# A change to a kernel

A Trainium2 kernel in raw Bass. Each change is traced through the code before it is run; then its result is given, and at the end why.

## The inputs

From the reference program:

~~~python
D_MODEL = 2048
BATCH = 1
SEQ = 256
DEPTH = 1
CHUNK = 64
HEAD_DIM = 128
SWA_Q_HEADS = 8
SWA_KV_HEADS = 2
WINDOW = 128
WINDOW_CHUNKS = WINDOW // CHUNK
SB_HEADS = 8
SB_BLOCK = 128
DN_HEADS = 8
DN_CONV = 4
SWA_Q_W = SWA_Q_HEADS * HEAD_DIM
SWA_KV_W = SWA_KV_HEADS * HEAD_DIM
SB_W = SB_HEADS * HEAD_DIM
DN_W = DN_HEADS * HEAD_DIM
IN_WIDTHS = (SWA_Q_W, SWA_KV_W, SWA_KV_W,
             SB_W, SB_W, SB_W,
             3 * DN_W, DN_HEADS, DN_HEADS, DN_W,
             D_MODEL, D_MODEL, D_MODEL)
N_IN = sum(IN_WIDTHS)
N_GROUPS = 4
EXPERTS_PER_GROUP = 8
N_EXPERTS = N_GROUPS * EXPERTS_PER_GROUP
TOP_K = 2
D_EXPERT = 512
MOE_BLOCK = 128
PLE_DIM = 256
kernel_name = "hybrid_swa_stickbreak_gdn_hiermoe"
~~~

The reference program's inputs, by name, type and shape:

~~~text
x: float32 [1, 256, 2048]
p: float32 [1, 1, 256, 256]
mix_norm: float32 [1, 2048]
w_in: float32 [1, 2048, 14864]
swa_q_norm: float32 [1, 128]
swa_k_norm: float32 [1, 128]
swa_sinks: float32 [1, 8]
sb_q_norm: float32 [1, 128]
sb_k_norm: float32 [1, 128]
dn_conv: float32 [1, 4, 3072]
dn_a_log: float32 [1, 8]
dn_dt_bias: float32 [1, 8]
dn_out_norm: float32 [1, 128]
w_branch_a: float32 [1, 1024, 2048]
w_branch_b: float32 [1, 1024, 2048]
w_branch_c: float32 [1, 1024, 2048]
w_out: float32 [1, 2048, 2048]
ffn_norm: float32 [1, 2048]
w_group: float32 [1, 2048, 4]
b_group: float32 [1, 4]
w_router: float32 [1, 2048, 32]
b_router: float32 [1, 32]
w_e_gate: float32 [1, 32, 2048, 512]
w_e_up: float32 [1, 32, 2048, 512]
w_e_down: float32 [1, 32, 512, 2048]
ple_norm: float32 [1, 2048]
w_ple_gate: float32 [1, 2048, 2048]
w_ple_proj: float32 [1, 256, 2048]
~~~

## The kernel

This version passes the check below. Parts that the changes do not touch are left out, as marked.

~~~python
import concourse.bass as bass
from concourse import mybir
from contextlib import ExitStack
F32 = mybir.dt.float32
F32R = mybir.dt.float32r
I32 = mybir.dt.int32
ALU = mybir.AluOpType
ACT = mybir.ActivationFunctionType
AX = mybir.AxisListType
ds = bass.ds
P = 128
D = 2048
KT = D // P
S = 256
TT = S // P
CH = 64
NCH = S // CH
NH = 8
# ... lines 19 to 21 left out
GATE = 8720
N_IN = GATE + 3 * D
NE, NG, EPG = 32, 4, 8
# ... lines 25 to 28 left out
HS = P ** -0.5
EPS = 1e-6
BIG = 1e30
F_NGC, F_BETA, F_BEG, F_KD, F_SINK, F_EGL, F_CONV = 0, 2, 4, 6, 8, 9, 13
NF = 25
# ... lines 34 to 39 stand in the diff
    ctx = ExitStack()
    with ctx:
        def sb(name, shape, dt=F32):
            return ctx.enter_context(nc.sbuf_tensor(name, shape, dt))
        sems = {}
        base = {name: (group, i) for group, names in (
            ("pool_step", ("iota", "ident", "consts")),
            ("pe_step", ("rows_bc", "abT", "ab_tok", "ksw_ss", "vT", "gc", "logits", "counts", "slots", "pT_mm")),
            ("act_step", ("x_rms", "abT_sb", "ksw_sq", "ksw_rt", "v_raw", "vt_sw", "ab_sp", "gc_exp", "egl", "x1_rms", "gexps",
                          "x3_rms")),
            ("dve_step", ("eps", "rb", "kT_sw", "ab_v", "g", "gc_sb", "maxes", "chosen", "windows", "jobs", "sel",
# ... lines 51 to 64 stand in the diff
                sems[name] = ctx.enter_context(nc.semaphore(name))
            return sems[name]
        def event(name, n):
            name, before = base.get(name, (name, 0))
            return sem(name), n + before
        ring_at = -(-nc.sbuf_base // 32) * 32
        ring = sb("ring", [P, 24576])
        x_tok_at = -(-nc.sbuf_base // 32) * 32
        x_tok = sb("x_tok", [P, TT, D])
        xnT_at = -(-nc.sbuf_base // 32) * 32
        xnT = sb("xnT", [P, KT, S])
        mo_at = -(-nc.sbuf_base // 32) * 32
# ... lines 77 to 83 stand in the diff
        nBb = hp[:, 2048:4096].rearrange("p (h s) -> p h s", h=NH)
        slot = [ring[:, 2048 * s:2048 * s + 2048].rearrange("p (t n) -> p t n", t=KT) for s in range(8)]
        arenas = [[ring, 16384, 24576], [mo, 0, 4096]]
        def tmp(n):
            for a in arenas:
# ... lines 89 to 94 left out
        za, sp, am, smx, pT = (tmp(384) for _ in range(5))
# ... lines 96 to 107 left out
        sm = sb("sm", [P, 16])
        head = sb("head", [P, NF, NH])
# ... lines 110 to 117 left out
        ident, ones, nones, negL, upper, capdn, nmask, cumc, sufc = (
            sb(n, [P, P]) for n in ("ident", "ones", "nones", "negL", "upper", "capdn", "nmask", "cumc", "sufc"))
# ... lines 120 to 133 left out
        tail = mo[:, KT * (NSLOT + WIN):10240]
# ... lines 135 to 138 left out
        ysb = raw_dn[:, :, :].rearrange("p a b -> p (a b)")[:, 0:512]
        pple = xnT[:, :, :].rearrange("p t s -> p (t s)").rearrange("p (t n) -> p t n", t=TT)
        h_tok = hp[:, :].rearrange("p (t k c) -> p t k c", t=TT, k=KT)
        x_n = hp[:, :].rearrange("p (t n) -> p t n", t=TT)
# ... lines 143 to 149 stand in the diff
        wl = [nc.alloc_sbuf_tensor_at(f"wl{p}", [P, KT, P], F32R, offset=ring_at + 8192 * p) for p in range(PAIRS)]
        h_hi = nc.alloc_sbuf_tensor_at("h_hi", [P, TT, KT, P], F32R, offset=xnT_at)
        h_lo = nc.alloc_sbuf_tensor_at("h_lo", [P, TT, KT, P], F32R, offset=hp_at)
        sel = nc.alloc_sbuf_tensor_at("sel", [P, TT, NSLOT], F32R, offset=mo_at + 4 * KT * (NSLOT + WIN))
        x3h = nc.alloc_sbuf_tensor_at("x3h", [P, KT, S], F32R, offset=mo_at + 4 * 4096)
        x3l = nc.alloc_sbuf_tensor_at("x3l", [P, KT, S], F32R, offset=hp_at)
# ... lines 156 to 169 stand in the diff
        bank = [ctx.enter_context(nc.psum_tensor(f"bank{i}", [P, 512], F32)) for i in range(8)]
        ab_psum = bank[6][:, 64:96].rearrange("p (t n) -> p t n", t=TT)
        w_in_v = w_in.rearrange("a (t p) n -> p (a t) n", p=P)
        w_br_v = [w.rearrange("a (t p) n -> p (a t) n", p=P) for w in (w_branch_a, w_branch_b, w_branch_c)]
        w_out_v = w_out.rearrange("a (t p) n -> p (a t) n", p=P)
# ... lines 175 to 185 left out
        def _(sp):
            sp.dma_start(x_tok[:], x.rearrange("a (t p) n -> p (a t) n", p=P)).then_inc(sem("x_in"), 16)
            sp.dma_start(ng[:], mix_norm.rearrange("a (t p) -> p (a t)", p=P)).then_inc(sem("ng_in"), 16)
            for s, c in enumerate((SWK, SWK + P)):
                sp.dma_start(slot[s], w_in_v[:, :, c:c + P]).then_inc(sem(f"full{s}"), 16)
            small = [(abw[:], w_in_v[:, :, DNAB:DNAB + 16]),
# ... lines 192 to 203 left out
            for i, (to, of) in enumerate(small):
                sp.dma_start(to, of).then_inc(sem("small_in"), 16)
            assert len(small) == SMALL
            for s, c in enumerate((SWV, SWV + P)):
                sp.dma_start(slot[2 + s], w_in_v[:, :, c:c + P]).then_inc(sem(f"full{2 + s}"), 16)
            for s in range(8):
                sp.wait_ge(*event("tile_mm", s + 1))
                sp.dma_start(slot[s % PAIRS], w_in_v[:, :, ds(tile_cols(s, 0), P)]).then_inc(sem(f"full{s % PAIRS}"), 16)
            with sp.Fori(1, NH) as h:
                for s in range(8):
# ... lines 214 to 249 stand in the diff
                sp.dma_start(pin[:, j, :], p.rearrange("l a (t p) n -> p (l a t) n", p=P)[:, j, :]).then_inc(sem("p_in"), 16)
            sp.dma_start(wpp[:], wpp_v).then_inc(sem("p_in"), 16)
            with sp.Fori(1, NE) as e:
                for i in range(6):
# ... lines 254 to 261 left out
            for j in range(NPL):
                for t in range(TT):
                    sp.wait_ge(*event("result", 2 * j + t + 1))
                    sp.dma_start(out_v[:, t, j * PN:j * PN + PN], x_tok[:, t, j * PN:j * PN + PN])\
# ... lines 266 to 268 left out
        def _(pool):
            sel_ = pool.affine_select
            pool.iota(ioi, pattern=[[1, NSLOT + WIN]], base=0, channel_multiplier=0)
            pool.memset(ident[:], 0.0)
# ... lines 273 to 277 left out
            pool.drain()
            pool.tensor_copy(iota[:], ioi).then_inc(sem("iota"), 1)
            sel_(out=ident[:], in_=ident[:], compare_op=ALU.not_equal, fill=1.0, base=0, pattern=[[-1, P]],
                 channel_multiplier=1).then_inc(sem("ident"), 1)
            sel_(out=negL[:], in_=nones[:], compare_op=ALU.is_ge, fill=0.0, base=0, pattern=[[-1, P]], channel_multiplier=1)
            sel_(out=upper[:], in_=ones[:], compare_op=ALU.is_gt, fill=0.0, base=0, pattern=[[1, P]], channel_multiplier=-1)
            for b in (0, 2):
                sel_(out=capsb[:, b, :], in_=capsb[:, b, :], compare_op=ALU.is_gt, fill=-BIG, base=0,
                     pattern=[[1, P]], channel_multiplier=-1)
            sel_(out=capdn[:], in_=capdn[:], compare_op=ALU.is_ge, fill=-BIG, base=0, pattern=[[1, P]], channel_multiplier=-1)
            sel_(out=nmask[:], in_=nones[:], compare_op=ALU.is_gt, fill=0.0, base=0, pattern=[[1, P]], channel_multiplier=-1)
            sel_(out=cumc[:], in_=ones[:], compare_op=ALU.is_ge, fill=0.0, base=0, pattern=[[1, P]], channel_multiplier=-1)
            sel_(out=sufc[:], in_=ones[:], compare_op=ALU.is_gt, fill=0.0, base=0, pattern=[[-1, P]], channel_multiplier=1)
            pool.drain()
# ... lines 292 to 294 left out
            pool.drain()
            pool.memset(sufc[CH:P, 0:CH], 0.0)
            pool.memset(masksw[CH:P, 1, CH:P], -BIG)
            pool.drain()
            pool.memset(masksw[0:CH, 0, CH:P], -BIG)
            pool.memset(masksw[0:CH, 2, CH:P], -BIG)
            pool.drain()
            pool.memset(masksw[:, 1, 0:CH], -BIG)
            pool.tensor_scalar(desc[:, 0:NG], iota[:, 0:NG], -1.0, float(NG), ALU.mult, ALU.add)
            pool.tensor_scalar(desc[:, NG:NG + NE], iota[:, 0:NE], -1.0, float(NE), ALU.mult, ALU.add)
            pool.tensor_scalar(thr[:], iota[0:NE, 0:8], float(WIN), float(WIN), ALU.mult, ALU.add)
            pool.drain().then_inc(sem("consts"), 1)
            def lo(p, t):
                pool.wait_ge(*event("w_hi", t + 1))
                pool.tensor_tensor(wl[p][:], slot[p], wh[p][:], ALU.subtract).then_inc(sem("w_lo"), 1)
            lo(0, 0)
            for i in range(8):
                t, k = i // 4, 4 * (i % 4)
                pool.wait_ge(*event("x_hi", i + 1))
                pool.tensor_tensor(xl[:, k:k + 4, t * P:t * P + P], xnT[:, k:k + 4, t * P:t * P + P],
                                   xh[:, k:k + 4, t * P:t * P + P], ALU.subtract).then_inc(sem("x_lo"), 1)
            lo(1, 1)
            pool.wait_ge(*event("small_in", 16 * SMALL))
            pool.tensor_copy(abh[:], abw)
            pool.drain()
            pool.tensor_tensor(abl[:], abw, abh[:], ALU.subtract).then_inc(sem("ab_parts"), 1)
            lo(2, 2)
            lo(3, 3)
            for s in range(8):
                lo(s % PAIRS, PRO + s)
# ... lines 325 to 336 stand in the diff
                    .then_inc(sem("h_lo"), 1)
            def ple_lo(j):
                pool.wait_ge(*event("p_hi", j + 1))
                pool.tensor_tensor(pll[j % 4][:], pl_slot[j % 4], plh[j % 2][:], ALU.subtract).then_inc(sem("p_lo"), 1)
            ple_lo(0)
            ple_lo(1)
            for i in range(8):
                t, k = i // 4, 4 * (i % 4)
                pool.wait_ge(*event("x3_hi", i + 1))
                pool.tensor_tensor(x3l[:, k:k + 4, t * P:t * P + P], x3T[:, k:k + 4, t * P:t * P + P],
                                   x3h[:, k:k + 4, t * P:t * P + P], ALU.subtract).then_inc(sem("x3_lo"), 1)
# ... lines 348 to 350 left out
        def _(pe):
            mm = pe.matmul
            pe.wait_ge(*event("ident", 1))
            def transposes(src, ready, evac, base):
                for i in range(8):
                    t, k = i // 4, 4 * (i % 4)
                    if i % 4 == 0:
                        pe.wait_ge(*event(ready, base // 4 + t + 1))
                    if i >= 4:
                        pe.wait_ge(*event(evac, base + i - 3))
                    for j in range(4):
                        m = pe.transpose(bank[2 + i % 4][:, j * P:j * P + P], src(t, k + j), ident[:])
                    m.then_inc(sem(evac + "_in"), 1)
            transposes(lambda t, k: x_n[:, t, k * P:k * P + P], "x_n", "xnT", 0)
            def tile(to, p, t, part=0, parts=1):
                steps = [(wh[p], x_, k) for k in range(KT) for x_ in (xh, xl)] + [(wl[p], xh, k) for k in range(KT)]
                n = len(steps) // parts
                if part == 0:
                    pe.wait_ge(*event("w_hi", t + 1))
                for i in range(part * n, part * n + n):
                    w_, x_, k = steps[i]
                    if i == 2 * KT:
                        pe.wait_ge(*event("w_lo", t + 1))
                    m = mm(to, w_[:, k, :], x_[:, k, :], start=(i == 0), stop=(i == len(steps) - 1))
                return m
            pe.wait_ge(*event("x_lo", 8))
            for g in range(2):
                tile(bank[0][:, g * S:g * S + S], g, g).then_inc(sem("tile_mm"), 1)
# ... lines 379 to 382 left out
            for i, (w_, x_) in enumerate(((abh, xh), (abh, xl), (abl, xh))):
                for k in range(KT):
                    m = mm(bank[7][0:16, 0:S], w_[:, k, :], x_[:, k, :], start=(i + k == 0), stop=(i == 2 and k == KT - 1))
# ... lines 386 to 391 left out
            for g in range(2):
                tile(bank[1][:, g * S:g * S + S], 2 + g, 2 + g).then_inc(sem("tile_mm"), 1)
# ... lines 394 to 408 left out
            def dense(h, q):
                s = q // 4
                if q % 4 == 0 and not (isinstance(h, int) and 8 * h + s < 2):
                    pe.wait_ge(*event("raw", 8 * h + s - 1))
                m = tile(bank[s % 2][:, 0:S], s % PAIRS, 8 * h + s + PRO, q % 4, 4)
                if q % 4 == 3:
                    m.then_inc(sem("tile_mm"), 1)
            def mix(m, n, dense):
# ... lines 417 to 505 left out
                for c in range(NCH):
                    t, r0 = c // 2, CH * (c % 2)
                    r = slice(r0, r0 + CH)
                    cc = slice(c * CH, c * CH + CH)
# ... lines 510 to 530 left out
                pe.wait_ge(*event("dn_osq", n))
                mm(bank[2][:, 0:S], ones[:], sq_dn[:, 0:S], start=True, stop=True).then_inc(sem("dn_oss"), 1)
            pe.wait_ge(*event("kT_sw", 1))
            pe.wait_ge(*event("v_raw", 1))
            for q in range(32):
# ... lines 536 to 578 stand in the diff
                for k in range(KT):
                    m = mm(bank[6][:, t * 36:t * 36 + 36], xnT[:, k, t * P:t * P + P], wr[:, k, :],
                           start=(k == 0), stop=(k == KT - 1))
            m.then_inc(sem("logits"), 1)
            pe.wait_ge(*event("chosen", 1))
# ... lines 584 to 595 left out
            mm(bank[2][:, 64:96], nwb, ident[0:NE, 0:NE], start=True, stop=True).then_inc(sem("slots"), 1)
# ... lines 597 to 612 left out
            def window(v, full, last):
                pe.wait_ge(*event("xw", v))
                pe.wait_ge(*event("hidden", v))
                for i, b in ((0, 0), (1, 0), (2, 1), (3, 1)):
                    pe.wait_ge(*event(f"mfull{i}", full))
                    for k in range(8):
                        for j in range(4):
# ... lines 620 to 622 left out
                            if last and i == 2 and k == 0 and j == 0:
# ... lines 624 to 637 left out
                pe.transpose(bank[2][:, S:S + P], hh, ident[:]).then_inc(sem("hT_mm"), 1)
                pe.wait_ge(*event("hidT", v))
                for i in range(2):
                    pe.wait_ge(*event(f"mfull{4 + i}", full))
# ... lines 642 to 650 left out
            def expert(e, e1):
                more = pe.value_load(jobs[0:1, 0, ds(e, 1)], min_val=0, max_val=7)
# ... lines 653 to 660 left out
            more = pe.value_load(jobs[0:1, 0, NE - 1:NE], min_val=0, max_val=7)
            w0 = pe.value_load(jobs[0:1, 1, NE - 1:NE], min_val=0, max_val=64)
            for t in range(TT):
                combine(w0 + more + 2, t).then_inc(sem("c_mm"), 1)
# ... lines 665 to 680 left out
            for i in range(NPL * TT):
                j, t = i // TT, i % TT
                b, rows_ = bank[4 + (i + 2) % 4][:, 0:PN], slice(t * P, t * P + P)
                if t == 0:
                    pe.wait_ge(*event("p_hi", j + 1))
# ... lines 686 to 691 left out
                if t == 0:
                    pe.wait_ge(*event("p_lo", j + 1))
# ... lines 694 to 703 left out
        def _(act):
            def f(out, in_, func, **kw):
                return act.activation(out, in_, func, **kw)
            def load_exp_ln():
                act.add_instruction(mybir.InstLoadActFuncSet(act_func_set_id=EXP_LN_SET, name=nc.get_next_instruction_name(),
                                                             engine=mybir.EngineType.Activation))
            def inverse_root(to, of, scale):
                f(to, of, ACT.Ln, scale=scale, bias=epsb[:, 0:1])
                act.drain()
                return f(to, to, ACT.Exp, scale=-0.5)
            load_exp_ln()
            def mean_squares(ready):
                for t in range(TT):
                    f(dump, x_tok[:, t, :], ACT.Square, accum_out=rs2[:, t:t + 1])
                    act.drain()
                inverse_root(rs2[:, 4:6], rs2[:, 0:2], 1.0 / D).then_inc(sem(ready), 1)
            act.wait_ge(*event("x_in", 16))
            act.wait_ge(*event("eps", 1))
            mean_squares("x_rms")
            def hi(h, s):
                p, before = s % PAIRS, 0 if isinstance(h, int) and h < 0 else 1 + 2 * h + s // PAIRS
                act.wait_ge(*event(f"full{p}", 16 * (before + 1)))
                f(wh[p][:], slot[p], ACT.Copy).then_inc(sem("w_hi"), 1)
            hi(-1, 0)
            hi(-1, 1)
            for i in range(8):
                t, k = i // 4, 4 * (i % 4)
                act.wait_ge(*event("xnT", i + 1))
                f(xh[:, k:k + 4, t * P:t * P + P], xnT[:, k:k + 4, t * P:t * P + P], ACT.Copy).then_inc(sem("x_hi"), 1)
# ... lines 733 to 735 left out
            f(abT[0:16, :], bank[7][0:16, 0:S], ACT.Copy).then_inc(sem("abT_sb"), 1)
            act.wait_ge(*event("tile_mm", 2))
            f(sq_sb, bank[0][:], ACT.Square).then_inc(sem("ksw_sq"), 1)
# ... lines 739 to 742 left out
            act.wait_ge(*event("tile_mm", 4))
            f(sq_dn, bank[1][:], ACT.Copy).then_inc(sem("v_raw"), 1)
            act.wait_ge(*event("vT", 1))
            f(vt_sw, bank[3][:].rearrange("p (g n) -> p g n", g=2), ACT.Copy).then_inc(sem("vt_sw"), 1)
# ... lines 747 to 750 left out
            act.drain()
            f(gt[:, 1, :], gt[:, 1, :], ACT.Exp, scale=-1.0)
            act.drain()
# ... lines 754 to 758 left out
            for i in range(0, 8, 2):
# ... lines 760 to 762 left out
                act.drain().then_inc(sem("Gb"), 1)
            f(head[:, F_EGL:F_EGL + 4, :], Gb.rearrange("p h (c s) -> p c h s", c=NCH)[:, :, :, CH - 1], ACT.Exp)\
                .then_inc(sem("egl"), 1)
            def evacuate(s, h):
                to = (raw_dn[:, 0, 3:], raw_dn[:, 1, 3:], raw_dn[:, 2, 3:], raw_v, raw_sb[:, 0, :], raw_sb[:, 1, :],
                      raw_z, raw_sw)[s]
                act.wait_ge(*event("tile_mm", 8 * h + s + PRO + 1))
                f(to, bank[s % 2][:, 0:S], ACT.Copy).then_inc(sem("raw"), 1)
            def mix(n, evac, hi, sigmoid_conv):
                act.drain()
                f(sq_sb, raw_sb[:, :, :].rearrange("p a s -> p (a s)"), ACT.Square).then_inc(sem("sb_sq"), 1)
                act.wait_ge(*event("dn_silu", n))
                f(sq_dn, cv[:, 0:2 * S], ACT.Square).then_inc(sem("dn_sq"), 1)
                f(sq_sw, raw_sw, ACT.Square).then_inc(sem("sw_sq"), 1)
# ... lines 777 to 780 left out
                act.wait_ge(*event("head", n))
# ... lines 782 to 787 left out
                f(v_sb, bank[5][:, 0:S].rearrange("p (t n) -> p t n", t=TT), ACT.Copy).then_inc(sem("sb_v"), 1)
# ... lines 789 to 792 left out
                act.drain()
                f(za, za, ACT.Exp, scale=-1.0)
                act.drain()
# ... lines 796 to 798 left out
                f(eG, Gb[:, ds(n - 1, 1), :].rearrange("p a s -> p (a s)"), ACT.Exp).then_inc(sem("dn_eg"), 1)
# ... lines 800 to 810 left out
                f(smx[:, P:3 * P], smx[:, P:3 * P], ACT.Exp, bias=sm[:, 3:4], accum_out=sm[:, 5:6])
                f(sm[:, 6:8], sm[:, 2:4], ACT.Exp, bias=hs[:, F_SINK:F_SINK + 1]).then_inc(sem("sw_exp"), 1)
# ... lines 813 to 816 left out
                f(pm, bank[7][:, 0:S], ACT.Copy).then_inc(sem("dn_roundp"), 1)
                act.wait_ge(*event("sw_prT", n))
                f(pT, bank[4][:, 0:384], ACT.Copy).then_inc(sem("sw_pT"), 1)
                hi(5)
                for r in range(5):
                    act.wait_ge(*event("dn_sqr", 6 * n - 5 + r))
                    f(pm, bank[7][:, 0:S], ACT.Copy).then_inc(sem("dn_roundp"), 1)
                    if r == 0:
                        act.wait_ge(*event("sw_av", n))
                        f(outs[:, 0, ds(n - 1, 1), :].rearrange("p a s -> p (a s)"), bank[5][:, 0:S], ACT.Copy)\
                            .then_inc(sem("sw_out"), 1)
                    if r == 3:
                        hi(6)
                    if r == 4:
                        f(ez, raw_z, ACT.Sigmoid).then_inc(sem("z_sig"), 1)
                        sigmoid_conv()
                    if r == 2:
                        evac(3)
                        act.wait_ge(*event("sb_av", n))
                        f(outs[:, 1, ds(n - 1, 1), :].rearrange("p a s -> p (a s)"), bank[5][:, S:2 * S], ACT.Copy)\
                            .then_inc(sem("sb_out"), 1)
                act.wait_ge(*event("dn_w", n))
                f(nwT, bank[7][:, 0:S], ACT.Copy, scale=-1.0).then_inc(sem("dn_nw"), 1)
                evac(4)
                hi(7)
                evac(5)
                hi(8)
# ... lines 844 to 846 left out
                f(sq_dn[:, 0:S], bank[4][:, 0:S], ACT.Square).then_inc(sem("dn_osq"), 1)
                hi(9)
# ... lines 849 to 851 left out
            def conv_sig(n):
                act.wait_ge(*event("dn_conv", n))
                f(ex, cv, ACT.Sigmoid).then_inc(sem("dn_sig"), 1)
            for s in range(8):
                hi(0, s + 2)
                evacuate(s, 0)
                if s == 5:
# ... lines 859 to 887 stand in the diff
            inverse_root(rs2[:, 4:6], rs2[:, 0:2], 1.0 / D).then_inc(sem("x1_rms"), 1)
            act.wait_ge(*event("logits", 1))
            for t in range(TT):
                f(h_hi[:, t, :, :], h_tok[:, t, :, :], ACT.Copy).then_inc(sem("h_hi"), 1)
            act.wait_ge(*event("maxes", 1))
            f(rsm[:, 8, :], rsm[:, 7, :], ACT.Exp)
            for t in range(TT):
                f(lg[:, t, 0:NG], lg[:, t, 0:NG], ACT.Exp, bias=rsm[:, 6, t:t + 1], accum_out=rsm[:, 9, t:t + 1])
            act.drain().then_inc(sem("gexps"), 1)
            for k in range(1, KT, 2):
                act.wait_ge(*event("gather_mm", k + 1))
                act.wait_ge(*event("gathered", k))
                f(xs[:, k, 0:NSLOT], bank[2 + k % 4][:], ACT.Copy, scale=ngf[:, k:k + 1]).then_inc(sem("gathered"), 1)
            def window(v):
                act.wait_ge(*event("gate_mm", v))
                f(eg, bank[0][:, 0:P], ACT.Sigmoid).then_inc(sem("gate_sig"), 1)
                act.wait_ge(*event("swT_mm", v))
                f(swT, bank[2][:, 0:S].rearrange("p (t n) -> p t n", t=TT), ACT.Copy).then_inc(sem("swT"), 1)
                act.wait_ge(*event("hT_mm", v))
                f(hT, bank[2][:, S:S + P], ACT.Copy).then_inc(sem("hidT"), 1)
                act.wait_ge(*event("y_mm", v))
                f(ysb, bank[3][:], ACT.Copy).then_inc(sem("y"), 1)
            act.wait_ge(*event("jobs", 1))
            with act.Fori(0, NE) as e:
                more = act.value_load(jobs[0:1, 0, ds(e, 1)], min_val=0, max_val=7)
                w0 = act.value_load(jobs[0:1, 1, ds(e, 1)], min_val=0, max_val=64)
                with act.Fori(0, more + 1) as w:
                    window(w0 + w + 1)
                act.drain().then_inc(sem("mused5"), 1)
            def ple_hi(j):
                act.wait_ge(*event(f"plfull{j % 4}", 16 * (j // 4 + 1)))
                f(plh[j % 2][:], pl_slot[j % 4], ACT.Copy).then_inc(sem("p_hi"), 1)
            ple_hi(0)
            ple_hi(1)
            load_exp_ln()
            act.wait_ge(*event("x2_all", 1))
            mean_squares("x3_rms")
            for i in range(8):
                t, k = i // 4, 4 * (i % 4)
                act.wait_ge(*event("x3T", i + 1))
                f(x3h[:, k:k + 4, t * P:t * P + P], x3T[:, k:k + 4, t * P:t * P + P], ACT.Copy).then_inc(sem("x3_hi"), 1)
            for i in range(NPL * TT):
# ... lines 930 to 933 left out
                f(pe_e[i % 2], bank[4 + (i + 2) % 4][:, 0:PN], ACT.Sigmoid).then_inc(sem("ple_sig"), 1)
# ... lines 935 to 937 left out
        def _(dve):
            tt, ts, stt = dve.tensor_tensor, dve.tensor_scalar, dve.scalar_tensor_tensor
            def nxt():
                dve.drain()
# ... lines 942 to 951 left out
            for t in range(TT):
                ts(x_n[:, t, :], x_tok[:, t, :], rs2[:, 4 + t:5 + t], None, ALU.mult).then_inc(sem("x_n"), 1)
# ... lines 954 to 971 left out
            tt(g_(0), ab_psum[:, :, 0:8], bc(rb[:, 0:8].unsqueeze(1), [P, TT, 8]), ALU.add).then_inc(sem("ab_v"), 1)
# ... lines 973 to 994 left out
            for i in range(8):
# ... lines 996 to 998 left out
                if i >= 1:
                    j = i - 1
                    if j % 2 == 0:
                        dve.wait_ge(*event("Gb", j // 2 + 1))
                        dve.engine_nop().then_inc(sem("diag_bc"), 1)
# ... lines 1004 to 1010 left out
            dve.drain().then_inc(sem("head"), 1)
            def tap(j, n):
                if j == 0:
                    dve.wait_ge(*event("raw", 8 * n - 5))
# ... lines 1015 to 1027 left out
            def mix(n, next_tap, next_silu):
                one = ds(n - 1, 1)
                dve.drain()
# ... lines 1031 to 1058 left out
                ts(sm[:, 2:4], sm[:, 0:2], hs[:, F_SINK:F_SINK + 1], -1.0, ALU.max, ALU.mult).then_inc(sem("sw_max"), 1)
# ... lines 1060 to 1067 left out
                dve.tensor_copy(p4[:, :, 1, :], bc(ident[:].unsqueeze(1), [P, TT, P])).then_inc(sem("dn_round"), 1)
                dve.wait_ge(*event("dn_eg", n))
                tt(eG, eG, qk_dn[:, 0:S], ALU.mult).then_inc(sem("decays_used"), 1)
# ... lines 1071 to 1073 left out
                tt(sm[:, 8:10], sm[:, 4:6], sm[:, 6:8], ALU.add)
                nxt()
                dve.reciprocal(sm[:, 10:12], sm[:, 8:10])
                nxt()
                ts(smx[:, 0:P], smx[:, 0:P], sm[:, 10:11], None, ALU.mult)
                ts(smx[:, P:3 * P], smx[:, P:3 * P], sm[:, 11:12], None, ALU.mult).then_inc(sem("sw_pr"), 1)
                for r in range(6):
# ... lines 1081 to 1084 left out
                    i = tt(p4[:, :, 1, :], b6[:, :, 1, :], p4[:, :, 1, :], ALU.add)
# ... lines 1086 to 1091 left out
                for c in range(NCH):
                    t, r = c // 2, slice(CH * (c % 2), CH * (c % 2) + CH)
                    dve.wait_ge(*event("dn_v", 4 * n - 3 + c))
                    dve.tensor_copy(vn[r, t * P:t * P + P], bank[6][r, t * P:t * P + P]).then_inc(sem("dn_vn"), 1)
                    if c < NCH - 1:
# ... lines 1097 to 1099 left out
                        else:
                            i = stt(state, state, hs[:, F_EGL + c:F_EGL + c + 1], bank[7][:, S:S + P], ALU.mult, ALU.add)
# ... lines 1102 to 1105 left out
                stt(outs[:, 2, one, :].rearrange("p a s -> p (a s)"), bank[4][:, 0:S], gains[:, 4:5], r_dn[:, 0:S],
                    ALU.mult, ALU.mult).then_inc(sem("head"), 1)
            for j in range(4):
                tap(j, 1)
            silu(1)
# ... lines 1111 to 1137 stand in the diff
                   ALU.mult).then_inc(sem("h_tok"), 1)
            evac_T(xnT, "hT", ngf)
            dve.wait_ge(*event("logits", 1))
            R = lambda i: rsm[:, i, :]
            b8 = lambda i, w: bc(rsm[:, i, :].unsqueeze(2), [P, TT, w])
            lp = bank[6][:, 0:72].rearrange("p (t n) -> p t n", t=TT)
            tt(lg[:], lp, bc(rb[:, 24:60].unsqueeze(1), [P, TT, 36]), ALU.add)
# ... lines 1145 to 1158 left out
            ts(gm, g4, 1.0, BIG, ALU.subtract, ALU.mult)
# ... lines 1160 to 1165 left out
            for t in range(TT):
                e4 = el[:, t, :].rearrange("p (g e) -> p g e", g=NG)
                tt(e4, e4, bc(gm[:, t, :].unsqueeze(2), [P, NG, EPG]), ALU.add)
            nxt()
            def first_max(m, first, one_hot, scratch):
# ... lines 1171 to 1176 left out
                dve.tensor_reduce(R(first), scratch, AX.X, ALU.max)
                nxt()
                tt(one_hot, bc(desc[:, NG:].unsqueeze(1), [P, TT, NE]), b8(first, NE), ALU.is_equal)
# ... lines 1180 to 1182 left out
            stt(el, oh1, -3e38, el, ALU.mult, ALU.add)
            nxt()
            first_max(4, 5, oh2, rt[:, 5])
            tt(R(7), R(4), R(2), ALU.subtract).then_inc(sem("maxes"), 1)
            O = rt[:, 6]
            tt(O, oh1, oh2, ALU.add).then_inc(sem("chosen"), 1)
# ... lines 1189 to 1195 left out
            ts(nwb, bc(thr[:, 0:1], [NE, P]), 1.0, None, ALU.add).then_inc(sem("windows"), 1)
# ... lines 1197 to 1214 left out
            ts(jobs[0:1, 0, :], bank[2][0:1, 64:96], 1.0, None, ALU.subtract).then_inc(sem("jobs"), 1)
# ... lines 1216 to 1240 left out
            dve.drain().then_inc(sem("y"), 1)
            dve.engine_nop().then_inc(sem("hidden"), 1)
            dve.engine_nop().then_inc(sem("x2"), 1)
            def add(v, t):
# ... lines 1245 to 1249 left out
            def window(v, c):
                dve.tensor_copy(xw, xs[:, :, ds(c, WIN)]).then_inc(sem("xw"), 1)
# ... lines 1252 to 1262 left out
            with dve.Fori(0, NE) as e:
                more = dve.value_load(jobs[0:1, 0, ds(e, 1)], min_val=0, max_val=7)
# ... lines 1265 to 1272 left out
            more = dve.value_load(jobs[0:1, 0, NE - 1:NE], min_val=0, max_val=7)
# ... lines 1274 to 1276 left out
            dve.drain().then_inc(sem("x2_all"), 1)
# ... lines 1278 to 1286 left out
            for t in range(TT):
                ts(x3n[:, t, :], x_tok[:, t, :], rs2[:, 4 + t:5 + t], None, ALU.mult).then_inc(sem("x3n"), 1)
# ... lines 1289 to 1291 left out
            for i in range(NPL * TT):
# ... lines 1293 to 1297 left out
                tt(x_tok[:, t, c], x_tok[:, t, c], pe_e[i % 2], ALU.add).then_inc(sem("result"), 1)
# ... lines 1299 to 1316 left out
~~~

## The check

Each version is built for the chip and then run in the instruction-level simulator with its race detector on. The run must end, and the outputs must be finite and agree with the reference within bounds. A version can fail by a data race, a semaphore race, a deadlock, NaN or inf, wrong values, a read of memory that it has not written, or a refusal by the build. The simulator fills memory that was never written with NaN and refuses most reads of bytes that still belong to an earlier tile. The race detector takes semaphore waits and drains, with what follows from them, as order. Queue order serves between TensorE's matmuls and transposes, except in the row-tile case below; on another engine it does not order a compute instruction's write after an earlier compute instruction's read, whatever the distance. It also counts as data races, when nothing orders them, two engines on one PSUM bank and 32-partition quadrant, reads included; two matmuls from different row tiles of one tiling mode into one bank and quadrant; and two Pool instructions in which different Q7 cores both read or both write the same 16 partitions, the cores being counted from each operand's start partition. A wait on an engine's compute instruction covers its earlier compute instructions. Most reads of SBUF or PSUM bytes last written under another tensor's name are refused, padding included.

## Change 1, to the kernel above

~~~diff
--- before.py
+++ after.py
@@ -34,6 +34,14 @@
 SMALL = 19
 EXP_LN_SET = 6
 PAIRS, PRO = 4, 4
+NG_U, NU, POOL_UNITS = 72, 88, 8
+def gate_units(i):
+    return range(4) if i == 0 else range(6 * i - 2, 6 * i + 2)
+def branch_units(i):
+    return range(6 * i + 8, 6 * i + 10) if i < 11 else range(70, 72)
+def out_units(n):
+    return range(NG_U + 4 * n, NG_U + 4 * n + 4)
+TRANSPOSE_AT = (26, 44, 62, 73)
 def hybrid_trunk(nc, x, p, mix_norm, w_in, swa_q_norm, swa_k_norm, swa_sinks, sb_q_norm, sb_k_norm, dn_conv,
                  dn_a_log, dn_dt_bias, dn_out_norm, w_branch_a, w_branch_b, w_branch_c, w_out, ffn_norm, w_group,
                  b_group, w_router, b_router, w_e_gate, w_e_up, w_e_down, ple_norm, w_ple_gate, w_ple_proj, out):
@@ -51,14 +59,13 @@
                           "x2_all", "pT"))) for i, name in enumerate(names)}
         base.update(h_tok=("x_n", 2), x3n=("x_n", 4), hT=("xnT", 8), hT_in=("xnT_in", 8), x3T=("xnT", 16),
                     x3T_in=("xnT_in", 16))
-        for b in range(3):
-            base[f"gfull{b}"] = (f"full{b}", 16 * (1 + 2 * NH))
-        base["g_hi"], base["g_lo"] = ("w_hi", PRO + 8 * NH), ("w_lo", PRO + 8 * NH)
+        for b in range(PAIRS):
+            base[f"ufull{b}"] = (f"full{b}", 16 * (1 + 2 * NH))
+        base["u_hi"], base["u_lo_pool"] = ("w_hi", PRO + 8 * NH), ("w_lo", PRO + 8 * NH)
         for b in range(4):
             base[f"plfull{b}"] = (f"mfull{b}", 16 * NE)
         base["x3_hi"], base["x3_lo"] = ("x_hi", 8), ("x_lo", 8)
-        base["p_hi"], base["p_lo"] = ("w_hi", PRO + 8 * NH + 3 * KT), ("w_lo", PRO + 8 * NH + 3 * KT)
-        base["wofull2"], base["wofull3"] = ("full0", 16 * (1 + 2 * NH + KT)), ("wofull0", 16)
+        base["p_hi"], base["p_lo"] = ("w_hi", PRO + 8 * NH + NU), ("w_lo", PRO + 8 * NH + POOL_UNITS)
         def sem(name):
             name = base.get(name, (name, 0))[0]
             if name not in sems:
@@ -77,7 +84,6 @@
         mo = sb("mo", [P, 10240])
         hp_at = -(-nc.sbuf_base // 32) * 32
         hp = sb("hp", [P, 4096])
-        merged = mo[:, 0:4096].rearrange("p (f s) -> p f s", f=KT)
         outs = mo[:, 4096:10240].rearrange("p (b h s) -> p b h s", b=3, h=NH)
         xs = mo[:, 0:KT * (NSLOT + WIN)].rearrange("p (t s) -> p t s", t=KT)
         Gb = hp[:, 0:2048].rearrange("p (h s) -> p h s", h=NH)
@@ -143,7 +149,7 @@
         x3T = hp[:, :].rearrange("p (t s) -> p t s", t=KT)
         x3n = mo[:, 0:4096].rearrange("p (t n) -> p t n", t=TT)
         dump = mo[:, 4096:6144]
-        br_slot = [hp[:, 1024 * b:1024 * b + 1024].rearrange("p (t n) -> p t n", t=8) for b in range(3)]
+        unit_slot = [ring[:, 2048 * i:2048 * i + 2048].rearrange("p (t n) -> p t n", t=4) for i in range(PAIRS)]
         xh = nc.alloc_sbuf_tensor_at("xh", [P, KT, S], F32R, offset=x_tok_at)
         xl = nc.alloc_sbuf_tensor_at("xl", [P, KT, S], F32R, offset=xnT_at)
         wh = [nc.alloc_sbuf_tensor_at(f"wh{p}", [P, KT, P], F32R, offset=ring_at + 8192 * (PAIRS + p)) for p in range(PAIRS)]
@@ -156,14 +162,18 @@
         plh = [nc.alloc_sbuf_tensor_at(f"plh{i}", [P, KT, 256], F32R, offset=ring_at + 16384 * (4 + i)) for i in range(2)]
         pll = [nc.alloc_sbuf_tensor_at(f"pll{i}", [P, KT, 256], F32R, offset=ring_at + 16384 * i) for i in range(4)]
         abh, abl = (nc.alloc_sbuf_tensor_at(n, [P, KT, 16], F32R, offset=mo_at + 4 * o) for n, o in (("abh", 8192), ("abl", 8448)))
-        wo_slot = [ring[:, c:c + 8192].rearrange("p (t n) -> p t n", t=KT) for c in (16384, 8192, 0, 16384)]
+        uh, ul = ([w[:].rearrange("p t n -> p (t n)").rearrange("p (k n) -> p k n", k=4) for w in ws] for ws in (wh, wl))
+        oh = nc.alloc_sbuf_tensor_at("oh", [P, 3, NH, S], F32R, offset=ring_at + 4 * 16384)
+        ol = nc.alloc_sbuf_tensor_at("ol", [P, 3, NH, S], F32R, offset=mo_at + 4 * 4096)
+        mh = nc.alloc_sbuf_tensor_at("mh", [P, KT, S], F32R, offset=mo_at)
+        ml = nc.alloc_sbuf_tensor_at("ml", [P, KT, S], F32R, offset=hp_at)
+        esig = [ring[:, 22528 + 512 * t:23040 + 512 * t] for t in range(TT)]
+        macc = [ring[:, 23552 + 512 * t:24064 + 512 * t] for t in range(TT)]
         m_flat = [ring[:, 4096 * i:4096 * i + 4096].rearrange("p (a n) -> p a n", a=1) for i in range(6)]
         m_gu = [ring[:, 4096 * i:4096 * i + 4096].rearrange("p (t n) -> p t n", t=8) for i in range(4)]
         m_down = [ring[:, 4096 * i:4096 * i + 4096].rearrange("p (a t n) -> p a t n", a=1, t=2) for i in (4, 5)]
         PN, NPL = 256, D // 256
         pl_slot = [ring[:, 4096 * i:4096 * i + 4096].rearrange("p (t n) -> p t n", t=KT) for i in range(4)]
-        esig = [ring[:, 14336 + 256 * b:14592 + 256 * b] for b in range(3)]
-        macc = ring[:, 15104:15360]
         pe_e = [mo[:, 8192 + 256 * i:8448 + 256 * i] for i in range(2)]
         wpp = hp[:, :].rearrange("p (t n) -> p t n", t=2)
         pin = raw_sb
@@ -214,36 +224,40 @@
                     sp.wait_ge(*event("tile_mm", 8 * h + s + 1))
                     sp.dma_start(slot[s % PAIRS], w_in_v[:, :, ds(tile_cols(s, 1) + (h - 1) * P, P)])\
                         .then_inc(sem(f"full{s % PAIRS}"), 16)
-            for b in range(3):
-                sp.wait_ge(*event("tile_mm", 8 * NH + b + 1))
-                sp.dma_start(slot[b], w_in_v[:, :, GATE + b * D:GATE + b * D + P]).then_inc(sem(f"gfull{b}"), 16)
-            sp.wait_ge(*event("decays_used", NH))
-            for b in range(3):
-                sp.dma_start(br_slot[b], w_br_v[b][:, :, 0:P]).then_inc(sem(f"bfull{b}"), 16)
-            sp.wait_ge(*event("head", NH + 1))
-            sp.dma_start(wo_slot[0], w_out_v[:, :, 0:512]).then_inc(sem("wofull0"), 16)
-            with sp.Fori(1, KT) as f:
-                for b in range(3):
-                    sp.wait_ge(*event(f"gused{b}", f))
-                    sp.dma_start(slot[b], w_in_v[:, :, ds(GATE + b * D + f * P, P)]).then_inc(sem(f"gfull{b}"), 16)
-                    sp.wait_ge(*event(f"bused{b}", f))
-                    sp.dma_start(br_slot[b], w_br_v[b][:, :, ds(P + (f - 1) * P, P)]).then_inc(sem(f"bfull{b}"), 16)
+            def unit_load(u):
+                if u < PAIRS:
+                    sp.wait_ge(*event("tile_mm", 8 * NH + u + 1))
+                else:
+                    sp.wait_ge(*event("unit_mm", u - PAIRS + 1))
+                if u >= NG_U:
+                    n, k = (u - NG_U) // 4, 4 * ((u - NG_U) % 4)
+                    of = w_out_v[:, k:k + 4, 512 * n:512 * n + 512]
+                else:
+                    for i in range(12):
+                        n, b = i // 3, i % 3
+                        if u in gate_units(i):
+                            k = 4 * (u - gate_units(i)[0])
+                            of = w_in_v[:, k:k + 4, GATE + b * D + 512 * n:GATE + b * D + 512 * n + 512]
+                        if u in branch_units(i):
+                            k = 4 * (u - branch_units(i)[0])
+                            of = w_br_v[b][:, k:k + 4, 512 * n:512 * n + 512]
+                sp.dma_start(unit_slot[u % PAIRS], of).then_inc(sem(f"ufull{u % PAIRS}"), 16)
+            for u in range(NU):
+                unit_load(u)
+                if u == 74:
+                    sp.wait_ge(*event("unit_mm", gate_units(11)[3] + 1))
+                    sp.dma_start(x_tok[:], x.rearrange("a (t p) n -> p (a t) n", p=P)).then_inc(sem("x_in"), 16)
             def expert_piece(i, e):
                 if i < 2:
                     return sp.dma_start(m_flat[i], weg_v[:, ds(e, 1), i * 4096:i * 4096 + 4096])
                 if i < 4:
                     return sp.dma_start(m_flat[i], weu_v[:, ds(e, 1), (i - 2) * 4096:(i - 2) * 4096 + 4096])
                 return sp.dma_start(m_down[i - 4], wed_v[:, ds(e, 1), 2 * (i - 4):2 * (i - 4) + 2, :])
-            for b in range(3):
-                sp.wait_ge(*event(f"gused{b}", KT))
-            sp.wait_ge(*event("merged", KT))
-            sp.dma_start(wo_slot[1], w_out_v[:, :, 512:1024]).then_inc(sem("wofull1"), 16)
-            sp.dma_start(x_tok[:], x.rearrange("a (t p) n -> p (a t) n", p=P)).then_inc(sem("x_in"), 16)
-            sp.dma_start(wo_slot[2], w_out_v[:, :, 1024:1536]).then_inc(sem("wofull2"), 16)
-            sp.wait_ge(*event("wo_mm", 2))
-            sp.dma_start(wo_slot[3], w_out_v[:, :, 1536:2048]).then_inc(sem("wofull3"), 16)
-            for i in (2, 3, 0, 1, 4, 5):
-                sp.wait_ge(*event("wo_mm", (6, 4, 8)[i // 2]))
+            for i in (4, 5, 0, 2, 1, 3):
+                if i == 4:
+                    sp.wait_ge(*event("mT_lo", 8))
+                elif i < 4:
+                    sp.wait_ge(*event("unit_mm", NU - 2 + 2 * (i % 2)))
                 expert_piece(i, 0).then_inc(sem(f"mfull{i}"), 16)
             sp.wait_ge(*event("gathered", KT))
             for j in range(TT):
@@ -325,12 +339,10 @@
             with pool.Fori(1, NH) as h:
                 for s in range(8):
                     lo(s % PAIRS, 8 * h + s + PRO)
-            def gates_lo(f):
-                for b in range(3):
-                    lo(b, 3 * f + b + PRO + 8 * NH)
-            gates_lo(0)
-            with pool.Fori(1, KT) as f:
-                gates_lo(f)
+            for u in range(POOL_UNITS):
+                pool.wait_ge(*event("u_hi", u + 1))
+                pool.tensor_tensor(ul[u % PAIRS], unit_slot[u % PAIRS], uh[u % PAIRS], ALU.subtract)\
+                    .then_inc(sem("u_lo_pool"), 1)
             for t in range(TT):
                 pool.wait_ge(*event("h_hi", t + 1))
                 pool.tensor_tensor(h_lo[:, t, :, :], h_tok[:, t, :, :], h_hi[:, t, :, :], ALU.subtract)\
@@ -536,43 +548,72 @@
                 dense(0, q)
             with pe.Fori(1, NH) as h:
                 mix(h - 1, h, lambda q: dense(h, q))
+            def unit(u, to, hi, lo, k0, first, last, part=0, parts=1):
+                p = u % PAIRS
+                steps = [(x_, w_, t, k) for x_, w_ in ((hi, uh), (lo, uh), (hi, ul)) for t in range(TT) for k in range(4)]
+                n = len(steps) // parts
+                if part == 0:
+                    pe.wait_ge(*event("u_hi", u + 1))
+                for j in range(part * n, part * n + n):
+                    x_, w_, t, k = steps[j]
+                    if j == 16 and u < POOL_UNITS:
+                        pe.wait_ge(*event("u_lo_pool", u + 1))
+                    elif j == 16:
+                        pe.wait_ge(*event("u_lo", u - POOL_UNITS + 1))
+                    m = mm(to[t][:], x_(k0 + k, t), w_[p][:, k, :], start=(first and j < 8 and k == 0),
+                           stop=(last and j >= 16 and k == 3))
+                if part == parts - 1:
+                    m.then_inc(sem("unit_mm"), 1)
+            tok = lambda t: slice(t * P, t * P + P)
+            def gate_unit(i, j, part=0, parts=1):
+                unit(gate_units(i)[j], bank[2 * (i % 2):2 * (i % 2) + 2], lambda k, t: xh[:, k, tok(t)],
+                     lambda k, t: xl[:, k, tok(t)], 4 * j, j == 0, j == 3, part, parts)
             def first_gates(q):
-                if 12 <= q < 28 and q % 2 == 0:
-                    b, part = (q - 12) // 8, (q - 12) // 2 % 4
-                    if part == 0:
-                        pe.wait_ge(*event("raw", 8 * NH + b - 1))
-                    m = tile(bank[b][:, 0:S], b, PRO + 8 * NH + b, part, 4)
-                    if part == 3:
-                        m.then_inc(sem(f"gused{b}"), 1)
+                if q == 0:
+                    pe.wait_ge(*event("raw", 8 * NH))
+                gate_unit(0, q // 8, q % 8, 8)
             mix(NH - 1, NH, first_gates)
             pe.wait_ge(*event("head", NH + 1))
-            def gates(f, first):
-                for b in range(3):
-                    if not first:
-                        pe.wait_ge(*event(f"gsig{b}", f))
-                    if not first or b == 2:
-                        tile(bank[b][:, 0:S], b, 3 * f + b + PRO + 8 * NH).then_inc(sem(f"gused{b}"), 1)
-                    pe.wait_ge(*event(f"bfull{b}", (f + 1) * 16))
-                    if not first:
-                        pe.wait_ge(*event("merged", f))
-                    for k in range(8):
-                        m = mm(bank[3 + b][:, 0:S], br_slot[b][:, k, :], outs[:, b, k, :], start=(k == 0), stop=(k == 7))
-                    m.then_inc(sem(f"bused{b}"), 1)
-            gates(0, True)
-            with pe.Fori(1, KT) as f:
-                gates(f, False)
-            pe.wait_ge(*event("merged", KT))
+            def gate(i):
+                if i >= 2:
+                    pe.wait_ge(*event("gsig", 2 * i - 2))
+                for j in range(4):
+                    gate_unit(i, j)
+            def branch(i):
+                b = i % 3
+                if i >= 1:
+                    pe.wait_ge(*event("prod", 2 * i))
+                if i < 3:
+                    pe.wait_ge(*event("o_hi", b + 1))
+                    pe.wait_ge(*event("o_lo", b + 1))
+                for j in range(2):
+                    unit(branch_units(i)[j], bank[4:6], lambda k, t: oh[:, b, k, tok(t)],
+                         lambda k, t: ol[:, b, k, tok(t)], 4 * j, j == 0, j == 1)
+            def merged_transposes(n):
+                for t in range(TT):
+                    pe.wait_ge(*event("merged", 2 * n + t + 1))
+                    if n:
+                        pe.wait_ge(*event("mT_lo", 2 * n - 1 + t))
+                    for j in range(4):
+                        m = pe.transpose(bank[6 + t][:, j * P:j * P + P], macc[t][:, j * P:j * P + P], ident[:])
+                    m.then_inc(sem("mT_in"), 1)
+            for i in range(12):
+                if i < 11:
+                    gate(i + 1)
+                if i in (3, 6, 9):
+                    merged_transposes(i // 3 - 1)
+                branch(i)
             for n in range(4):
-                for t in range(TT):
-                    i = 2 * n + t
-                    if t == 0:
-                        pe.wait_ge(*event(f"wofull{n}", 16))
-                    if i >= 2:
-                        pe.wait_ge(*event("x1", i - 1))
-                    for k in range(KT):
-                        m = mm(bank[6 + t][:], merged[:, k, t * P:t * P + P], wo_slot[n][:, k, :],
-                               start=(k == 0), stop=(k == KT - 1))
-                    m.then_inc(sem("wo_mm"), 1)
+                pe.wait_ge(*event("gsig", 22 + 2 * n if n < 2 else 24))
+                if n >= 2:
+                    pe.wait_ge(*event("x1", 2 * n - 2))
+                for j in range(4):
+                    if n == 0:
+                        pe.wait_ge(*event("mT_lo", 2 * j + 2))
+                    unit(out_units(n)[j], bank[2 * (n % 2):2 * (n % 2) + 2], lambda k, t: mh[:, k, tok(t)],
+                         lambda k, t: ml[:, k, tok(t)], 4 * j, j == 0, j == 3)
+                    if n == 0 and j == 0:
+                        merged_transposes(3)
             transposes(lambda t, k: h_tok[:, t, k, :], "h_tok", "hT", 0)
             pe.wait_ge(*event("hT", 8))
             for t in range(TT):
@@ -859,29 +900,46 @@
                     conv_sig(1)
             with act.Fori(1, NH) as h:
                 mix(h, lambda s: evacuate(s, h), lambda s: hi(h, s), lambda: conv_sig(h + 1))
-            mix(NH, lambda s: None, lambda s: hi(NH, s) if s == 2 else None, lambda: None)
-            def gate_hi(b, t):
-                act.wait_ge(*event(f"gfull{b}", 16 * (t + 1)))
-                f(wh[b][:], slot[b], ACT.Copy).then_inc(sem("g_hi"), 1)
-            def gates(f1, more):
-                for b in range(3):
-                    act.wait_ge(*event(f"gused{b}", f1))
-                    f(esig[b], bank[b][:, 0:S], ACT.Sigmoid).then_inc(sem(f"gsig{b}"), 1)
-                    if more:
-                        gate_hi(b, f1)
-            gates(1, True)
-            with act.Fori(2, KT) as f1:
-                act.wait_ge(*event("merged", f1 - 1))
-                gates(f1, True)
-            act.wait_ge(*event("merged", KT - 1))
-            gates(KT, False)
-            load_exp_ln()
-            for i in range(8):
-                n, t = i // 2, i % 2
-                act.wait_ge(*event("x1", i + 1))
-                f(dump[:, n * 512:n * 512 + 512], x_tok[:, t, n * 512:n * 512 + 512], ACT.Square,
-                  accum_out=sm[:, 4 * t + n:4 * t + n + 1])
-                act.drain()
+            def unit_hi(u):
+                act.wait_ge(*event(f"ufull{u % PAIRS}", 16 * (u // PAIRS + 1)))
+                f(uh[u % PAIRS], unit_slot[u % PAIRS], ACT.Copy).then_inc(sem("u_hi"), 1)
+            def first_units(s):
+                if s in (2, 3, 5, 6, 7, 8):
+                    unit_hi(s if s < 4 else s - 1)
+            mix(NH, lambda s: None, first_units, lambda: None)
+            def sig(i):
+                act.wait_ge(*event("unit_mm", gate_units(i)[3] + 1))
+                if i:
+                    act.wait_ge(*event("prod", 2 * i))
+                for t in range(TT):
+                    f(esig[t], bank[2 * (i % 2) + t][:], ACT.Sigmoid).then_inc(sem("gsig"), 1)
+            def merged_hi(n):
+                for t in range(TT):
+                    act.wait_ge(*event("mT_in", 2 * n + t + 1))
+                    f(mh[:, 4 * n:4 * n + 4, t * P:t * P + P], bank[6 + t][:].rearrange("p (k n) -> p k n", k=4), ACT.Copy)\
+                        .then_inc(sem("mT_hi"), 1)
+            def x1_squares(n):
+                for t in range(TT):
+                    act.wait_ge(*event("x1", 2 * n + t + 1))
+                    f(dump[:, n * 512:n * 512 + 512], x_tok[:, t, n * 512:n * 512 + 512], ACT.Square,
+                      accum_out=sm[:, 4 * t + n:4 * t + n + 1])
+                    act.drain()
+            act.wait_ge(*event("head", NH + 1))
+            for b in range(3):
+                f(oh[:, b, :, :], outs[:, b, :, :], ACT.Copy).then_inc(sem("o_hi"), 1)
+            sig(0)
+            for u in range(8, NU):
+                if u % 6 == 1 and 13 <= u <= 73:
+                    sig((u - 7) // 6)
+                if u - 3 in TRANSPOSE_AT:
+                    merged_hi(TRANSPOSE_AT.index(u - 3))
+                if u == 80:
+                    load_exp_ln()
+                if u in (83, 87):
+                    x1_squares((u - 83) // 4)
+                unit_hi(u)
+            x1_squares(2)
+            x1_squares(3)
             for t in range(TT):
                 f(sm[:, 8 + 4 * t:12 + 4 * t], sm[:, 4 * t:4 * t + 4], ACT.Copy, accum_out=rs2[:, t:t + 1])
             act.drain()
@@ -1111,27 +1169,48 @@
             with dve.Fori(1, NH) as h:
                 mix(h, lambda j: tap(j, h + 1), lambda: silu(h + 1))
             mix(NH, lambda j: None, lambda: None)
-            def gates(f1, at_):
-                for b in range(3):
-                    dve.wait_ge(*event(f"gsig{b}", f1))
-                    dve.wait_ge(*event(f"bused{b}", f1))
-                    i = tt(esig[b], esig[b], bank[3 + b][:, 0:S], ALU.mult)
-                    if b:
-                        nxt()
-                        to = macc if b == 1 else merged[:, at_, :].rearrange("p a s -> p (a s)")
-                        i = tt(to, esig[b], esig[0] if b == 1 else macc, ALU.add)
-                i.then_inc(sem("merged"), 1)
-            dve.wait_ge(*event("head", NH + 1))
-            gates(1, ds(0, 1))
-            with dve.Fori(2, KT + 1) as f1:
-                gates(f1, ds(f1 - 1, 1))
-            for i in range(8):
-                n, t = i // 2, i % 2
-                dve.wait_ge(*event("wo_mm", i + 1))
-                o = x_tok[:, t, n * 512:n * 512 + 512]
-                if i == 0:
-                    dve.wait_ge(*event("x_in", 32))
-                tt(o, o, bank[6 + t][:], ALU.add).then_inc(sem("x1"), 1)
+            def unit_lo(u):
+                dve.wait_ge(*event("u_hi", u + 1))
+                tt(ul[u % PAIRS], unit_slot[u % PAIRS], uh[u % PAIRS], ALU.subtract).then_inc(sem("u_lo"), 1)
+            def prod(i):
+                b = i % 3
+                dve.wait_ge(*event("gsig", 2 * i + 2))
+                dve.wait_ge(*event("unit_mm", branch_units(i)[1] + 1))
+                if i >= 3 and b == 0:
+                    dve.wait_ge(*event("mT_in", 2 * (i // 3)))
+                for t in range(TT):
+                    tt(macc[t] if b == 0 else esig[t], esig[t], bank[4 + t][:], ALU.mult).then_inc(sem("prod"), 1)
+                if b:
+                    nxt()
+                    for t in range(TT):
+                        m = tt(macc[t], macc[t], esig[t], ALU.add)
+                        if b == 2:
+                            m.then_inc(sem("merged"), 1)
+            def merged_lo(n):
+                for t in range(TT):
+                    dve.wait_ge(*event("mT_hi", 2 * n + t + 1))
+                    tt(ml[:, 4 * n:4 * n + 4, t * P:t * P + P], bank[6 + t][:].rearrange("p (k n) -> p k n", k=4),
+                       mh[:, 4 * n:4 * n + 4, t * P:t * P + P], ALU.subtract).then_inc(sem("mT_lo"), 1)
+            def x1_add(n):
+                dve.wait_ge(*event("unit_mm", out_units(n)[3] + 1))
+                dve.wait_ge(*event("x_in", 32))
+                for t in range(TT):
+                    o = x_tok[:, t, n * 512:n * 512 + 512]
+                    tt(o, o, bank[2 * (n % 2) + t][:], ALU.add).then_inc(sem("x1"), 1)
+            for b in range(3):
+                dve.wait_ge(*event("o_hi", b + 1))
+                tt(ol[:, b, :, :], outs[:, b, :, :], oh[:, b, :, :], ALU.subtract).then_inc(sem("o_lo"), 1)
+            for u in range(POOL_UNITS, NU):
+                if u % 6 == 1 and u >= 13 and (u - 13) // 6 < 11:
+                    prod((u - 13) // 6)
+                if u == 75:
+                    prod(11)
+                if u - 3 in TRANSPOSE_AT:
+                    merged_lo(TRANSPOSE_AT.index(u - 3))
+                if u in (79, 83, 87):
+                    x1_add((u - 79) // 4)
+                unit_lo(u)
+            x1_add(3)
             dve.wait_ge(*event("x1_rms", 1))
             for t in range(TT):
                 ts(h_tok[:, t, :, :], x_tok[:, t, :].rearrange("p (c k) -> p k c", k=KT), rs2[:, 4 + t:5 + t], None,
~~~

### Trace

**Step 1. The diff in order.**
- Constants: NU=88 units, 72 of them gate or branch; POOL_UNITS=8; TRANSPOSE_AT.
- Bases: `ufull{b}` starts at 272 on `full{b}`. `u_hi` and `u_lo_pool` start at 68. `p_hi` starts at 156 and `p_lo` at 76.
- Views: `merged`, `br_slot` and `wo_slot` go. `unit_slot` takes ring floats 0..8192, over wl. `uh` and `ul` are views of wh and wl.
- Allocations: `oh` at ring 16384..22528, `esig` at 22528..23552, `macc` at 23552..24576, `ol` over outs, `mh` at mo 0..4096, `ml` over hp.
- SP: `unit_load`, the x_tok reload, and the first expert loads in a new order.
- Pool: lows of units 0..7.
- PE: units of 24 matmuls. Gates use banks 0-3, branches 4-5, transposes 6-7, outputs 0-3.
- ACT: unit highs, `oh`, sigmoids, `mh`, x1 squares.
- DVE: `ol`, unit lows, products and sums, `ml`, x1 adds.

**Step 2. Do the inherited counts fit?** Each full semaphore has 1+16=17 loads, so 272. `u_hi` 1 and 2 come from mix(7)'s `hi(7, 8)` and `hi(7, 9)`, which wait for 16*18, the first unit load. They copy all 2048 floats, which the 4x512 view reads back in the same flat order. `first_units` adds 2..7 and the loop adds 8..87, so w_hi ends at 156. w_lo ends at 68+8=76. The calls hi(2) and hi(3) are partly in left-out lines.

**Step 3. Slot reuse.** `unit_load(0)` waits for tile_mm 65, the last tile on slot 0 (index 64). Load 4 waits for unit_mm 1, load 50 for unit_mm 47, load 87 for unit_mm 84. PE increments after reading both uh and ul, and it waited for the low part, so the subtraction has also finished. ACT reaches uh only through ufull. These are ordered.

**Step 4. PE unit order and flags.** Gate 0 takes 0..3, gate 1 takes 4..7, branch 0 takes 8,9, gate 2 takes 10..13, and gate 11 takes 64..67. Branch 11 takes 70,71 and the outputs start at 72. In `steps`, start falls at j=0 and j=4, one per bank, in the first unit only. Stop falls at j=19 and j=23 of the last. Eight parts of three cover all 24.

**Step 5. Can `first_gates` hang?** `raw` 64 is reached inside ACT's mix(7). Unit 4's high sits at hi(5) and needs q=7. Unit 5's sits at hi(6), r==3, and needs q=15, which heads with `evac(3)` at r==2 already needed. Unit 7's sits at hi(8) and needs q=31. PE's `dn_osq` wait is near the end of mix, so a cycle would need an unprinted wait. None is visible.

**Step 6. First trips after the mixes.** ACT waits for head 9, copies oh, and runs sig(0) on unit_mm 4. DVE subtracts into ol after o_hi. Outs written by ACT reach that point through dn_osq, dn_oss and head. PE branch(0) waits for o_hi and o_lo. DVE at u=13 runs prod(0), waiting for gsig 2 and unit_mm 10. ACT at u=13 runs sig(1), waiting for unit_mm 8 and prod 2. The run advances.

**Step 7. Is `esig` free when the next sigmoid overwrites it?** The writer is ACT:
`act.wait_ge(*event("prod", 2 * i))`, then `f(esig[t], bank[2 * (i % 2) + t][:], ACT.Sigmoid)`.
The reader is DVE:
`tt(macc[t] if b == 0 else esig[t], esig[t], bank[4 + t][:], ALU.mult).then_inc(sem("prod"), 1)`, and for b=1 or 2, after `nxt()`, `m = tt(macc[t], macc[t], esig[t], ALU.add)`.
- i=0: b=0, so the product goes to macc and esig has no later read. Prod 2 is enough for sig(1).
- i=1: b=1. The multiplies bring prod to 4. DVE drains, then adds esig[0] and esig[1] into macc. These adds come after the increments and carry none themselves.
- ACT at u=19 runs sig(2). It waits for unit_mm 14 and prod 4, then writes esig[0] and esig[1].

**Step 8. Does another wait close it?** Before sig(2), ACT last ran unit_hi(18), whose load needs unit_mm 15, so PE had finished unit 14. Unit 14 needs u_lo for 14, which DVE issued before prod(1) at u=19. DVE's next signal after the adds is unit_lo(19), which itself waits for u_hi 20, and ACT raises that only after sig(2). No chain can therefore carry the completion of the adds into sig(2). The `nxt()` between multiply and add orders those two on DVE and does not hold ACT. ScalarE and VectorE are independent processors joined only by semaphores, per the Trainium skill's architecture page. The write after this read is unordered.

**Step 9. Other trips.** For i=2, sig(3) waits for prod 6, again raised before the adds. `merged` is raised on those adds, but ACT does not wait for it there. Ten of the eleven later sigmoids are candidates, seven or more with b=1 or 2 before them. Correction: predecessors 0..10 with b≠0 are 1,2,4,5,7,8,10, so exactly seven.

**Step 10. Transposes.** Transposes of n wait for merged 2n+t+1 and for mT_lo of the earlier n. prod(3) overwrites macc only after mT_in 2. ACT and then DVE read banks 6 and 7 in turn, through mT_hi. This part is ordered.

**Step 11. Tail.** Output 0 waits for gsig 22, output 1 for 24, outputs 2 and 3 for x1 2 and 4. The x_tok reload waits for unit_mm 68, the last reader of xh. Expert pieces 0 and 2 wait for 86, pieces 1 and 3 for 88, and 4 and 5 for mT_lo 8, after branch 11 and the last macc read. PSUM operands go only to ACT and DVE, at most one per DVE instruction.

**Step 12. Weighing.** The counts and the progress of all engines hold on the printed lines. The one fault found is the release of esig by `prod` before the adds read it, first at sig(2) against prod(1)'s adds. The missing edge does not depend on timing, so a detector that works from semaphores and drains should report it. The forecast is a data race in SBUF.

Verdict before the run: it fails with a data race (chance of passing: 4 in 100).

### Result

The version failed with a data race.

~~~text
RaceCondition: Single-core race (core 0)
READ(ring) without proper synchronization with prior op WRITE(ring) which is Activation instruction #509, but this READ is only synchronized with Activation instructions through #508.
Prior Instruction I-6345 : ACT Activation wait:S[prod]>=4 out=[dt.float32@ring_set+22528:[[24576, 128], [1, 512]]] in=[dt.float32@bank0_set:[[512, 128], [1, 512]], 0, 1, 0] func=ActivationFunctionType.Sigmoid  update:S[gsig]++1
Current Instruction I-7145 : DVE TensorTensor out=[dt.float32@ring_set+23552:[[24576, 128], [1, 512]]] in=[dt.float32@ring_set+23552:[[24576, 128], [1, 512]], dt.float32@ring_set+22528:[[24576, 128], [1, 512]]] op=AluOpType.add 
~~~

## Trying a fix

Steps 7 and 8 found it. ACT I-6345 writes esig[0] at ring+22528 on prod>=4; DVE I-7145 is prod(1)'s add reading it. A repair can signal after the adds for b=1, and equally for b=2, where merged already does.

~~~diff
--- before.py
+++ after.py
@@ -911,5 +911,5 @@
                 act.wait_ge(*event("unit_mm", gate_units(i)[3] + 1))
                 if i:
-                    act.wait_ge(*event("prod", 2 * i))
+                    act.wait_ge(*(event("prod", 2 * i) if i % 3 else event("merged", 2 * (i // 3))))
                 for t in range(TT):
                     f(esig[t], bank[2 * (i % 2) + t][:], ACT.Sigmoid).then_inc(sem("gsig"), 1)
@@ -1180,11 +1180,12 @@
                     dve.wait_ge(*event("mT_in", 2 * (i // 3)))
                 for t in range(TT):
-                    tt(macc[t] if b == 0 else esig[t], esig[t], bank[4 + t][:], ALU.mult).then_inc(sem("prod"), 1)
+                    m = tt(macc[t] if b == 0 else esig[t], esig[t], bank[4 + t][:], ALU.mult)
+                    if b != 1:
+                        m.then_inc(sem("prod"), 1)
                 if b:
                     nxt()
                     for t in range(TT):
                         m = tt(macc[t], macc[t], esig[t], ALU.add)
-                        if b == 2:
-                            m.then_inc(sem("merged"), 1)
+                        m.then_inc(sem("merged" if b == 2 else "prod"), 1)
             def merged_lo(n):
                 for t in range(TT):
~~~

For b=1 the two prod increments move from the multiplies to the adds, so every prod total stays two per prod(i). After b=2, sig(3), sig(6) and sig(9) wait for merged 2, 4 and 6, raised by the preceding adds. The adds need no later ACT or PE work, so no cycle appears. PE's release of banks 4 and 5 stays covered. The remaining risk is a second fault in the tail or in left-out lines that this race hid. Chance of passing: 80 in 100.

The patched version passed the check.

The pass confirms that the patched waits close the race; the patched version was not run on a chip. It is a cure: after b=1 or 2, `sig` waits for the adds themselves. It also adds an order that the race does not need: PE's `branch(2)`, `branch(5)`, `branch(8)` and `branch(11)` also wait on prod and now wait for the b=1 adds, though banks 4 and 5 are free after the multiplies. The `merged` hunk for b=2 was not tested alone.

## Why change 1 failed

A wait orders only what the counted instruction covers, and an increment on a multiply does not cover a later add on DVE. The Trainium skill's architecture page decides it: engines are independent and meet only through semaphores. Before the change ACT waited for `merged` of the previous round, raised on its last add. A chip is exposed too: the add can take the next sigmoid in place of the product.

The trace in hindsight. The forecast was right, and for the real cause. Step 7 decided it, and step 8 correctly excluded a second path.

Step 5 says that unit 5's high needs q=15, "which heads with `evac(3)` at r==2 already needed"; that is said of the earlier heads, since in `mix(NH, lambda s: None, ...)` evac does nothing.

Step 9 says "Ten of the eleven later sigmoids are candidates"; the number is seven, as its own correction states.

Steps 2, 5 and 6 rest partly on left-out lines of the mixes. The patched version leaves the unit counts, slot reuse and tail waits alone, so its pass bears them out as far as the check reaches.

To carry over. When a buffer is overwritten by another engine on a semaphore, check that the count is raised by the last instruction that reads the buffer or by one ordered after it, or that another wait carries that read's completion. An increment on an earlier read, such as an in-place multiply followed by an add, is not enough alone.
